# A change to a kernel

A Trainium2 kernel in Tile. Each change is traced through the code before it is run; then its result is given, and at the end why.

## The inputs

From the reference program:

~~~python
D_MODEL = 1024
BATCH = 1
SEQ = 256
DEPTH = 2
GRID_W = 64
CTX_LEN = 256
N_MIXERS = 4
D_FF = -(-8 * D_MODEL // (3 * 256)) * 256
DEEPNORM_ALPHA = (2 * DEPTH) ** 0.25
DEEPNORM_BETA = (8 * DEPTH) ** -0.25
LN_EPS = 1e-5
RMS_EPS = 1e-6
ROPE_BASE = 10000.0
CHUNK = 64
NEG_INF = -1e30
RET_HEADS = 4
RET_DK = D_MODEL // RET_HEADS
RET_DV = 2 * RET_DK
NA_HEADS = 16
NA_DH = D_MODEL // NA_HEADS
NA_WIN_ROWS = 8
NA_WIN_COLS = 16
NA_QBLOCK_W = 16
NA_BAND_W = NA_QBLOCK_W + NA_WIN_COLS
MLA_HEADS = 16
MLA_NOPE = 64
MLA_ROPE = 32
MLA_V = 64
MLA_Q_LORA = 512
MLA_KV_LORA = 256
MLA_QBLOCK = 128
HG_EXPAND = 128
HG_HEADS = D_MODEL // HG_EXPAND
HG_DI = D_MODEL // HG_HEADS
HG_FDIM = HG_HEADS * HG_EXPAND
kernel_name = 'hybrid_interleaved_flow_backbone'
_drawn_inputs = setup_inputs
def setup_inputs(seed: int = 0) -> dict:
    key = jax.random.key(seed)
    ks = iter(jax.random.split(key, 32))
    nrm = lambda shape, std: std * jax.random.normal(next(ks), shape, jnp.float32)
    D, F, beta = D_MODEL, D_FF, DEEPNORM_BETA
    ret_decay_base = jnp.log(-jnp.log1p(-(2.0 ** (-5.0 - jnp.arange(RET_HEADS, dtype=jnp.float32)))))
    return {
        'x': nrm((BATCH, SEQ, D), 1.0),
        'c': nrm((BATCH, D), 1.0),
        'ctx': nrm((BATCH, CTX_LEN, D), 1.0),
        'c_ctx': nrm((D,), 1.0),
        'ada_w': nrm((DEPTH, D, 6 * D), D ** -0.5),
        'ada_b': nrm((DEPTH, 6 * D), 0.01),
        'ln_g': 1.0 + nrm((DEPTH, 2, D), 0.01),
        'ln_b': nrm((DEPTH, 2, D), 0.01),
        'ffn_w13': nrm((DEPTH, D, 2 * F), D ** -0.5),
        'ffn_w2': nrm((DEPTH, F, D), beta * F ** -0.5),
        'ret_w_in': nrm((D, 2 * RET_HEADS * RET_DK + 2 * RET_HEADS * RET_DV), D ** -0.5),
        'ret_decay': ret_decay_base[None, :] + nrm((2, RET_HEADS), 0.01),
        'ret_w_out': nrm((RET_HEADS * RET_DV, D), beta * (RET_HEADS * RET_DV) ** -0.5),
        'na_w_qkv': nrm((D, 3 * NA_HEADS * NA_DH), D ** -0.5),
        'na_rpb': nrm((NA_HEADS, 2 * NA_WIN_ROWS - 1, 2 * NA_WIN_COLS - 1), 0.02),
        'na_w_out': nrm((NA_HEADS * NA_DH, D), beta * (NA_HEADS * NA_DH) ** -0.5),
        'mla_w_down': nrm((D, MLA_Q_LORA + MLA_KV_LORA + MLA_ROPE), D ** -0.5),
        'mla_q_norm': 1.0 + nrm((MLA_Q_LORA,), 0.01),
        'mla_kv_norm': 1.0 + nrm((MLA_KV_LORA,), 0.01),
        'mla_w_uq': nrm((MLA_Q_LORA, MLA_HEADS * (MLA_NOPE + MLA_ROPE)), MLA_Q_LORA ** -0.5),
        'mla_w_ukv': nrm((MLA_KV_LORA, MLA_HEADS * (MLA_NOPE + MLA_V)), MLA_KV_LORA ** -0.5),
        'mla_w_out': nrm((MLA_HEADS * MLA_V, D), beta * (MLA_HEADS * MLA_V) ** -0.5),
        'hg_w_in': nrm((D, 3 * HG_FDIM + 2 * HG_HEADS * HG_DI), D ** -0.5),
        'hg_lower_bounds': nrm((DEPTH, HG_FDIM), 0.1),
        'hg_norm_g': 1.0 + nrm((HG_DI,), 0.01),
        'hg_w_out': nrm((HG_HEADS * HG_DI, D), beta * (HG_HEADS * HG_DI) ** -0.5),
    }
def setup_inputs(seed=0):
    import zlib
    import numpy as np
    out = dict(_drawn_inputs(seed))
    spreads = {}
    factors = {'ada_b': 5.587, 'ln_g': 2.808, 'ln_b': 2.726, 'na_rpb': 64.0}
    for name, (base, spread) in spreads.items():
        noise = np.random.default_rng([zlib.crc32(name.encode()), seed]).standard_normal(out[name].shape)
        drawn = base * np.exp(spread * noise) if base else spread * noise
        out[name] = __import__('jax').numpy.asarray(drawn.astype(out[name].dtype))
    for name, factor in factors.items():
        out[name] = (out[name] * factor).astype(out[name].dtype)
    return out
~~~

## The kernel

This version passes the check below. Parts that the changes do not touch are left out, as marked.

~~~python
from contextlib import ExitStack
import concourse.bass as bass
import concourse.tile as tile
from concourse import mybir
from concourse.masks import make_identity
from concourse._compat import with_exitstack
F32 = mybir.dt.float32
F32R = mybir.dt.float32r
BF16 = mybir.dt.bfloat16
AF = mybir.ActivationFunctionType
ALU = mybir.AluOpType
PE, SP, DVE, POOL, ACT = (mybir.EngineType.PE, mybir.EngineType.SP, mybir.EngineType.DVE, mybir.EngineType.Pool,
                      mybir.EngineType.Activation)
DRAM = bass.MemoryType.DRAM
PSUM = bass.MemoryType.PSUM
P = 128
D = 1024
KT = D // P
NLAT = 256
NCTX = 256
NTOK = NLAT + NCTX
DFF = 2816
FT = DFF // P
HF = FT // 2
ALPHA = 4 ** 0.25
LN_EPS = 1e-5
RMS_EPS = 1e-6
RET_H = 4
NA_H = 16
UNIT = 1024
CTX_FIRST = (2, 3, 0, 1)
def n_units():
    ret = RET_H * (4 + 4 + 4 + 4)
    ffn = 2 * FT + FT
    na = 8 + 8 + 8 + 8
    return ret + ffn + na + ffn
@with_exitstack
def backbone(ctx: ExitStack, tc: tile.TileContext, wpack, adapack, cond, condcol, xT, xtok, adab, lncol, lnrow,
             decay, delta, rope, rpb, mask8, out):
    nc = tc.nc
    LOW, HIGH = dict(bufs=1, side="left"), dict(bufs=1, side="right")
    wsplit = ctx.enter_context(tc.tile_pool(name="wsplit", **LOW))
    atp = ctx.enter_context(tc.tile_pool(name="atp", **LOW))
    const = ctx.enter_context(tc.tile_pool(name="const", **HIGH))
    wst = ctx.enter_context(tc.tile_pool(name="wst", **HIGH))
    act = ctx.enter_context(tc.tile_pool(name="act", **HIGH))
    psum = ctx.enter_context(tc.tile_pool(name="psum", bufs=8, space=PSUM))
    dram = ctx.enter_context(tc.tile_pool(name="dram", bufs=1, space=DRAM))
    class Phase:
        def __init__(self, name, *stationary):
            self.name, self.stationary = name, stationary
        def __enter__(self):
            self.stack = ExitStack()
            self.lo = self.stack.enter_context(tc.tile_pool(name=self.name + "_lo", **LOW))
            self.hi = self.stack.enter_context(tc.tile_pool(name=self.name, **HIGH))
            return self
        def __exit__(self, *e):
            self.stack.close()
        def tile(self, shape, dtype, tag=None, name=None, **kw):
            pool = self.lo if (tag or name).startswith(self.stationary) else self.hi
            return pool.tile(shape, dtype, tag=tag or "", name=name, **kw)
    def bank(name):
        return psum.tile([P, 512], F32, tag="bank", name=name)
    class Stream:
        BUFS = 5
        def __init__(self):
            self.raw = {}
            self.units = {}
            self.place = {}
            self.on_pool = set()
            self.ahead = self.BUFS - 1
            self.loaded = self.split = self.used = 0
            self.total = n_units()
        def more(self, pool, n, until):
            for i, u in enumerate(range(self.split, until)):
                if i % (self.BUFS + n) < n:
                    self.place[u] = (pool, "xhi", "xlo", n)
            self.ahead = self.BUFS - 1 + n
        def load_to(self, n):
            n = min(n, self.total)
            while self.loaded < n:
                i = self.loaded
                t = wst.tile([P, UNIT], F32, tag="raw", name=f"raw{i}", bufs=3)
                nc.sync.dma_start(t, wpack[i])
                self.raw[i] = t
                self.loaded += 1
        def split_to(self, n):
            n = min(n, self.total)
            while self.split < n:
# ... lines 90 to 93 left out
                hi = pool.tile([P, UNIT], F32R, tag=th, name=f"whi{u}", bufs=bufs)
                lo = pool.tile([P, UNIT], F32R, tag=tl, name=f"wlo{u}", bufs=bufs)
# ... lines 96 to 100 left out
        def next(self):
            self.split_to(self.used + self.ahead)
            self.load_to(self.split + 3)
            u = self.used
            self.used += 1
            ada.pump()
            return self.units.pop(u)
    stream = Stream()
    def mm3(o, s, m, start, stop):
        nc.tensor.matmul(o, s[0], m[0], start=start, stop=False)
        nc.tensor.matmul(o, s[0], m[1], start=False, stop=False)
        nc.tensor.matmul(o, s[1], m[0], start=False, stop=stop)
    def cut(pair, *idx):
        return pair[0][idx], pair[1][idx]
    def split_into(pair, src, lo_eng=None, src2=None):
        return (nc.scalar.copy(pair[0], src),
                (lo_eng or nc.vector).tensor_tensor(out=pair[1], in0=src, in1=pair[0].bitcast(F32), op=ALU.subtract))
    l0stack = ExitStack()
    l0 = l0stack.enter_context(tc.tile_pool(name="l0", **HIGH))
    condb = [(const, l0)[s].tile([P, D], F32, name=f"cond{s}") for s in range(2)]
    adab_sb = const.tile([P, 2, 48], F32, name="adab_sb")
    ccol = const.tile([P, KT], F32, name="ccol")
    chi = const.tile([P, KT], F32R, name="chi")
    clo = const.tile([P, KT], F32R, name="clo")
    def load_cond():
        nc.sync.dma_start(condb[0], cond[0:1, :].partition_broadcast(P))
        nc.sync.dma_start(ccol, condcol)
        nc.scalar.activation(ccol, ccol, AF.Silu)
        nc.scalar.activation(condb[0], condb[0], AF.Silu)
    def spread_cond():
        nc.vector.tensor_copy(out=chi, in_=ccol)
        nc.vector.tensor_tensor(out=clo, in0=ccol, in1=chi.bitcast(F32), op=ALU.subtract)
        for half in range(2):
            b = bank(f"cond_{half}")
            for i in range(4):
                k = 4 * half + i
                for n, c in enumerate((chi, clo)):
                    nc.tensor.matmul(b[:, i * P:i * P + P], c[:, k:k + 1].to_broadcast([P, P]), identr,
                                     start=i == 0 and n == 0, stop=i == 3 and n == 1)
            nc.scalar.copy(condb[1][:, half * 512:half * 512 + 512], b)
    def load_adab():
        nc.sync.dma_start(adab_sb, adab)
        for l in range(2):
            for g in (1, 4):
                sl = adab_sb[:, l, 8 * g:8 * g + 8]
                nc.gpsimd.tensor_scalar(out=sl, in0=sl, scalar1=1.0, scalar2=0.0, op0=ALU.add, op1=ALU.add)
    adacol = [[const.tile([P, 48], F32, name=f"ada{l}{s}") for s in range(2)] for l in range(2)]
    class Ada:
# ... lines 149 to 163 left out
        def load_to(self, n):
            while self.loaded < min(n, len(self.jobs)):
                i = self.loaded
                if i < 16 and i % 3:
                    t = self.extra(i)
                else:
                    t = wst.tile([P, D], F32, tag="adaraw", name=f"adaraw{i}", bufs=2)
                nc.sync.dma_start(t, adapack[i])
                self.tiles[i] = t
                self.loaded += 1
        def column(self, i, s):
            l, m, _ = self.jobs[i]
            self.load_to(i + 1)
            junk = wst.tile([P, D], BF16, tag="junk", name=f"junk{i}_{s}", bufs=1)
            nc.vector.tensor_tensor_reduce(
                out=junk, in0=self.tiles[i], in1=condb[s], scale=1.0, scalar=adab_sb[:, l, m:m + 1],
                op0=ALU.mult, op1=ALU.add, accum_out=adacol[l][s][:, m:m + 1])
        def run(self, n):
            while self.done < min(n, len(self.jobs)):
                for s in self.jobs[self.done][2]:
                    self.column(self.done, s)
                self.tiles.pop(self.done)
                self.done += 1
                if self.done in self.hooks:
                    self.hooks.pop(self.done)()
        RATES = ((48, 0.5), (64, 0.7), (96, 1.0))
        def pump(self):
            if self.done < 16:
                return
            self.credit += next((r for n, r in self.RATES if self.done < n), 1.0)
            while self.credit >= 1:
                self.credit -= 1
                self.run(self.done + 1)
    ada = Ada()
    ident = const.tile([P, P], F32, name="ident")
    make_identity(nc, ident)
    identr = const.tile([P, P], F32R, name="identr")
    nc.gpsimd.tensor_copy(out=identr, in_=ident)
    mhalf = const.tile([P, 4], F32, name="mhalf")
    nc.gpsimd.memset(mhalf, -0.5)
    ones = const.tile([P, 1], F32, name="ones")
    nc.gpsimd.memset(ones, 1.0)
    lnc = const.tile([P, 4, 2, KT], F32, name="lnc")
    gscr = dram.tile([2, 2, 2, D], F32, name="gscr")
    gateb = {}
    def load_gate(l, g, s):
        scr = gscr[l, g, s]
        nc.sync.dma_start(scr.rearrange("(k p) -> p k", p=P), adacol[l][s][:, 8 * (3 * g + 2):8 * (3 * g + 2) + 8])
        t = (act, l0)[s].tile([P, D], F32, tag=f"gate{s}", name=f"gateb{l}{g}{s}")
        nc.sync.dma_start(t, scr.unsqueeze(0).partition_broadcast(P))
        gateb[(l, g, s)] = t
    lnrows = {}
    def load_ln(pool, tags, l, g, scale=True):
        r = []
        for i in range(2):
            hs = []
            for half in range(2):
                t = pool.tile([P, 512], F32, tag=tags[2 * i + half], name=f"ln{l}{g}{i}{half}")
                nc.sync.dma_start(t, lnrow[2 * l + g, i:i + 1, half * 512:half * 512 + 512].partition_broadcast(P))
                if scale:
                    nc.gpsimd.tensor_scalar(out=t, in0=t, scalar1=ALPHA, scalar2=0.0, op0=ALU.mult, op1=ALU.add)
                hs.append(t)
            r.append(hs)
        lnrows[(l, g)] = r
    aT = [(atp.tile([P, NTOK], F32R, name=f"aTh{k}"), atp.tile([P, NTOK], F32R, name=f"aTl{k}"))
          for k in range(KT)]
    z = [(act, l0)[t // 2].tile([P, D], F32, name=f"z{t}") for t in range(4)]
    def rms_pow(src, scale, eps, name, n=1):
        a = act.tile([P, n], F32, tag=f"pw_a{n}", name=f"pa_{name}", bufs=4)
        b = act.tile([P, n], F32, tag=f"pw_b{n}", name=f"pb_{name}", bufs=4)
        nc.gpsimd.tensor_scalar(out=a, in0=src, scalar1=scale, scalar2=eps, op0=ALU.mult, op1=ALU.add)
        nc.gpsimd.tensor_tensor(out=b, in0=a, in1=mhalf[:, 0:n], op=ALU.pow)
        return b
    with Phase("ret", "yTh", "yTl", "vh", "vl", "kh", "kl") as rp:
        cosT = rp.tile([P, NLAT], F32, name="cosT")
        sinT = rp.tile([P, NLAT], F32, name="sinT")
        dlt = rp.tile([P, 384], F32, tag="yTh2", name="dlt")
        lg = rp.tile([P, 8], F32, name="lg")
        Dt = {}
        dscr = dram.tile([RET_H, P, 2, 384], F32, name="dscr")
        qk_ps = [None] * 4
        v_ps = [None] * 4
        ada.extra = lambda i: rp.tile([P, D], F32, tag=("qh", "ql", "kh", "kl")[(i // 3 * 2 + i % 3 - 1) % 4],
                                      name=f"adaraw{i}")
        xts = {}
        lasts = []
        def load_x(kt):
            xts[kt] = rp.tile([P, NTOK], F32, tag=f"yT{'hl'[kt % 2]}{kt // 2 % 2}", name=f"xt{kt}")
            nc.sync.dma_start(xts[kt], xT[kt])
        DEC = 5
        WHOLE = 6
        ams = {}
        def low(kt):
            nc.vector.tensor_tensor(out=aT[kt][1], in0=ams[kt], in1=aT[kt][0].bitcast(F32), op=ALU.subtract)
        ORD = ("axw", "awx")
        REG = {PE, DVE, POOL, ACT, SP}
        region = tc.manual_schedule(engines=REG)
        region.__enter__()
        load_cond()
# ... lines 263 to 268 left out
        spread_cond()
        qk_ps = [bank(f"qk0_{f}") for f in range(4)]
        v_ps = [bank(f"v0_{t}") for t in range(4)]
        for kt in range(KT):
            if kt + 1 < KT:
# ... lines 274 to 280 left out
            am = ams[kt] = rp.tile([P, NTOK], F32, tag=f"v{'hl'[kt % 2]}{CTX_FIRST[kt // 2]}", name=f"am{kt}")
# ... lines 282 to 284 left out
            if split:
                u = (wsplit.tile([P, UNIT], F32R, tag="whi", name=f"whi{kt}", bufs=stream.BUFS),
                     wsplit.tile([P, UNIT], F32R, tag="wlo", name=f"wlo{kt}", bufs=stream.BUFS))
                nc.scalar.copy(u[0], raw)
            for s in range(2):
                sl = slice(s * NLAT, s * NLAT + NLAT)
                for i in (2 * kt, 2 * kt + 1):
                    ada.column(i, s)
# ... lines 293 to 296 left out
            ada.done += 2
            lasts.append(nc.scalar.copy(aT[kt][0], am))
            if split:
                nc.vector.tensor_tensor(out=u[1], in0=raw, in1=u[0].bitcast(F32), op=ALU.subtract)
                low(kt)
                for f in range(4):
                    mm3(qk_ps[f], cut(u, slice(None), slice(f * P, f * P + P)), aT[kt], False, kt == KT - 1)
                for t in CTX_FIRST:
                    mm3(v_ps[t], cut(aT[kt], slice(None), slice(t * P, t * P + P)), cut(u, slice(None), slice(512, 1024)),
                        False, kt == KT - 1)
            else:
                for s in range(2):
                    sl = slice(s * NLAT, s * NLAT + NLAT)
                    for f in range(4):
                        nc.tensor.matmul(qk_ps[f][:, sl], raw[:, f * P:f * P + P], am[:, sl],
                                         start=kt == 0 and s == 0, stop=False)
                    for t in range(2 * s, 2 * s + 2):
                        nc.tensor.matmul(v_ps[t], am[:, t * P:t * P + P], raw[:, 512:1024], start=kt == 0, stop=False)
        for kt in range(WHOLE):
            low(kt)
# ... lines 317 to 322 left out
        dp = [rp.tile([P, 384], F32, tag=tg, name=f"dp{i}") for i, tg in enumerate(("g2", "yTl2", "sqsum"))]
        lgw = rp.tile([P, 2, 8], F32, name="lgw")
        def decay_prep():
            nc.scalar.activation(lg, lg, AF.Exp)
            nc.gpsimd.tensor_scalar(out=lg, in0=lg, scalar1=-1.0, scalar2=0.0, op0=ALU.mult, op1=ALU.add)
            nc.gpsimd.tensor_scalar(out=lgw[:, 0], in0=lg, scalar1=256.0, scalar2=0.0, op0=ALU.mult, op1=ALU.add)
            nc.gpsimd.tensor_scalar(out=lgw[:, 1], in0=lg, scalar1=-1.0, scalar2=0.0, op0=ALU.mult, op1=ALU.add)
            nc.scalar.activation(dp[0], dlt, AF.Relu)
            nc.scalar.activation(dp[1], dlt, AF.Relu, scale=-1.0)
            nc.gpsimd.memset(dp[2], 1.0)
            nc.gpsimd.affine_select(out=dp[2], in_=dp[2], compare_op=ALU.not_equal, fill=2.0, base=-128,
                                    pattern=[[1, 384]], channel_multiplier=-1)
        def load_decay(h):
            Dt[h] = rp.tile([P, 2, 384], F32, tag="Dt", name=f"Dt{h}")
            nc.sync.dma_start(Dt[h], dscr[h])
        def decay_table(h):
            D_ = rp.tile([P, 2, 384], F32, tag="Dt", name=f"Dw{h}")
            e = [rp.tile([P, 384], F32, tag=f"yT{'hl'[i]}3", name=f"de{i}_{h}") for i in range(2)]
# ... lines 341 to 344 left out
            x = [rp.tile([P, 384], F32, tag=f"yT{'hl'[i]}3", name=f"dx{i}_{h}") for i in range(2)]
            for i, rate in enumerate((lg[:, h:h + 1], lgw[:, 1, 4 + h:5 + h])):
                nc.scalar.activation(x[i], dlt, AF.Exp, scale=rate, bias=lgw[:, 0, 4 * i + h:4 * i + h + 1])
            nc.gpsimd.tensor_tensor(out=D_[:, 0, :], in0=x[0], in1=x[1], op=ALU.add)
            if h:
                nc.sync.dma_start(dscr[h], D_)
# ... lines 351 to 361 left out
        def qk_evac(h, which, ps):
            f = rp.tile([P, 2, NTOK], F32, tag="qf", name=f"qf{h}{which}", bufs=1)
            scale = 1.0 / 16.0 if which == "q" else 1.0
            m = [rp.tile([P, NLAT], F32, tag=f"rm{i}", name=f"rm{i}_{h}{which}") for i in range(2)]
            x = [f[:, i, 0:NLAT] for i in range(2)]
            def times(o, i, table):
                nc.vector.scalar_tensor_tensor(out=o, in0=ps[i][:, 0:NLAT], scalar=scale, in1=table, op0=ALU.mult,
                                               op1=ALU.mult)
# ... lines 370 to 377 left out
            pr = (rp.tile([P, 2, NTOK], F32R, tag=f"{which}h", name=f"{which}h{h}"),
                  rp.tile([P, 2, NTOK], F32R, tag=f"{which}l", name=f"{which}l{h}"))
            split_into(pr, f)
            qk[(h, which)] = pr
        def v_evac(h, ps):
            for t in CTX_FIRST:
                pr = (rp.tile([P, 512], F32R, tag=f"vh{t}", name=f"vh{t}_{h}"),
                      rp.tile([P, 512], F32R, tag=f"vl{t}", name=f"vl{t}_{h}"))
                split_into(pr, ps[t])
                vv[(h, t)] = pr
        def proj_qk(h):
            for which in "qk":
                ps = []
                for i in range(2):
                    u = stream.next()
                    b = bank(f"{which}{h}_{i}")
                    for kt in range(KT):
                        mm3(b, cut(u, slice(None), slice(kt * P, kt * P + P)), aT[kt], kt == 0, kt == KT - 1)
                    ps.append(b)
                qk_evac(h, which, ps)
        def proj_rows(nm):
            ps = [bank(f"{nm}_{t}") for t in range(4)]
            for uu in range(4):
                u = stream.next()
                for t in range(4):
                    for i in range(2):
                        kt = 2 * uu + i
                        mm3(ps[t], cut(aT[kt], slice(None), slice(t * P, t * P + P)),
                            cut(u, slice(None), slice(i * 512, i * 512 + 512)), kt == 0, kt == KT - 1)
            return ps
        def proj_g(h):
            for i in range(4):
                u = stream.next()
                b = bank(f"g{h}_{i}")
                for kt in range(KT):
                    mm3(b, cut(u, slice(None), slice(kt * P, kt * P + P)), aT[kt], kt == 0, kt == KT - 1)
                g = rp.tile([P, NTOK], F32, tag=f"g{i}", name=f"g{i}_{h}")
                nc.scalar.activation(g, b, AF.Silu)
                gg[(h, i)] = g
        def scores(h):
            kp, qp = qk[(h, "k")], qk[(h, "q")]
            for st in CTX_FIRST:
# ... lines 420 to 424 left out
                pf = rp.tile([P, NTOK], F32, tag="pf", name=f"pf{h}_{st}", bufs=2)
# ... lines 426 to 432 left out
                if h < RET_H - 1:
                    pr = (rp.tile([P, n], F32R, tag=f"yTh{st}", name=f"ph{h}_{st}"),
                          rp.tile([P, n], F32R, tag=f"yTl{st}", name=f"pl{h}_{st}"))
# ... lines 436 to 441 left out
        def values(h):
            for i in range(4):
# ... lines 444 to 447 left out
                if i == 0:
                    acc = rp.tile([P, NTOK], F32, tag="sqsum", name=f"sqsum{h}")
                    nc.scalar.activation(acc, b, AF.Square)
                else:
                    sq = rp.tile([P, NTOK], F32, tag="pf", name=f"sq{h}_{i}", bufs=2)
# ... lines 453 to 456 left out
                pr = (rp.tile([P, NTOK], F32R, tag=f"yTh{i}", name=f"yTh{h}_{i}"),
                      rp.tile([P, NTOK], F32R, tag=f"yTl{i}", name=f"yTl{h}_{i}"))
# ... lines 459 to 461 left out
        def rms(h):
            b = bank(f"ss{h}")
            for t in range(4):
                nc.tensor.matmul(b[:, t:t + 1], sqsum[h][:, t * P:t * P + P], ones, start=t == 0, stop=t == 3)
            c = act.tile([P, 4], F32, tag="ss", name=f"ssq{h}")
            nc.vector.tensor_copy(c, b[:, 0:4])
            rstd[h] = rms_pow(c, 1.0 / 512.0, RMS_EPS, f"r{h}", 4)
        def out_half(h, half):
# ... lines 470 to 472 left out
            ps = {}
            def part(t, uu, i):
                k = 2 * uu + i
                mm3(ps[t], cut(yT[(h, k)], slice(None), slice(t * P, t * P + P)),
                    cut(us[uu], slice(None), slice(i * 512, i * 512 + 512)), k == 0, k == 3)
# ... lines 478 to 483 left out
        def head_add(h, t, cs, b, eng):
            t2 = act.tile([P, 512], F32, tag="t2", name=f"t2_{h}{t}{cs.start}", bufs=2)
            nc.vector.scalar_tensor_tensor(out=t2, in0=b, scalar=rstd[h][:, t:t + 1], in1=gateb[(0, 0, t // 2)][:, cs],
                                           op0=ALU.mult, op1=ALU.mult)
            eng.tensor_tensor(out=z[t][:, cs], in0=t2, in1=z[t][:, cs], op=ALU.add)
        T2, Z0, E1, E2, BA = 2, nc.vector, 2, 7, range(7)
        def out_last():
            us = [stream.next() for _ in range(4)]
            feed = Feed(lambda n, i, name: rp.tile([P, n], F32, tag=f"rm{i % 3}", name=name), 0, 0, (2, 3), nc.gpsimd, BA)
            banks = {}
            def products(t, half, ks=range(4)):
                if ks[0] == 0:
                    banks[(t, half)] = bank(f"w3_{half}_{t}")
                for k in ks:
                    mm3(banks[(t, half)], cut(yT[(3, k)], slice(None), slice(t * P, t * P + P)),
                        cut(us[2 * half + k // 2], slice(None), slice((k % 2) * 512, (k % 2) * 512 + 512)),
                        k == 0, k == 3)
            def add(t, half, st, eng):
                head_add(3, t, slice(half * 512, half * 512 + 512), banks[(t, half)], eng)
                st.part(half * 512, 512)
# ... lines 504 to 532 left out
        def gate_adds(l, g, t, parts, banks):
            t2s = []
            for c0, w in parts:
                t2 = act.tile([P, 512], F32, tag="t2", name=f"t2_{l}{g}{t}{c0}", bufs=2)[:, :w]
                nc.vector.tensor_tensor(out=t2, in0=banks[(t, c0)][:, :w], in1=gateb[(l, g, t // 2)][:, c0:c0 + w],
                                        op=ALU.mult)
                t2s.append(t2)
            for (c0, w), t2 in zip(parts, t2s):
                zz = z[t][:, c0:c0 + w]
                nc.vector.tensor_tensor(out=zz, in0=t2, in1=zz, op=ALU.add)
        def gate_add(l, g, t, cs, b, eng):
            t2 = act.tile([P, 512], F32, tag="t2", name=f"t2_{l}{g}{t}{cs.start}", bufs=2)[:, :cs.stop - cs.start]
            nc.vector.tensor_tensor(out=t2, in0=b, in1=gateb[(l, g, t // 2)][:, cs], op=ALU.mult)
            eng.tensor_tensor(out=z[t][:, cs], in0=t2, in1=z[t][:, cs], op=ALU.add)
        class Stats:
            def __init__(self, l, g, t, n):
                self.t, self.w, self.name = t, D // n, f"{l}{g}{t}"
                self.st = act.tile([P, n, 6], F32, tag=f"bst{n}", name=f"bst{l}{g}{t}", bufs=2)
            def part(self, c0, w):
                for c in range(c0, c0 + w, self.w):
                    nc.vector.bn_stats(self.st[:, c // self.w, :], z[self.t][:, c:c + self.w])
            def finish(self):
                mv = act.tile([P, 2], F32, tag="bmv", name=f"bmv{self.name}", bufs=4)
                nc.vector.bn_aggr(mv, self.st)
                return mv, rms_pow(mv[:, 1:2], 1.0, LN_EPS, f"n{self.name}")
        def normalise(t, mv, r):
            nc.vector.tensor_scalar(out=z[t], in0=z[t], scalar1=mv[:, 0:1], scalar2=r, op0=ALU.subtract, op1=ALU.mult)
        def normalise_act(t, mv, r):
            nc.scalar.activation(z[t], z[t], AF.Identity, bias=shift_of(mv, r, f"a{t}"), scale=r)
        def norm(l, g, t, last=False):
            st = Stats(l, g, t, 2)
            st.part(0, D)
            (normalise if last else normalise_act)(t, *st.finish())
        def shift_of(mv, r, name):
            m = act.tile([P, 1], F32, tag="nmr", name=f"nmr{name}", bufs=4)
            nc.gpsimd.tensor_scalar(out=m, in0=mv[:, 0:1], scalar1=-1.0, scalar2=r, op0=ALU.mult, op1=ALU.mult)
            return m
        def residual(l, g, t):
            gt, bt = lnrows[(l, g)]
            for half in range(2):
                zz = z[t][:, half * 512:half * 512 + 512]
                nc.gpsimd.tensor_tensor(out=zz, in0=zz, in1=gt[half], op=ALU.mult)
                nc.gpsimd.tensor_tensor(out=zz, in0=zz, in1=bt[half], op=ALU.add)
        affine = {}
        def make_affine(l, g, l2, g2, s):
            ab = act.tile([P, 2, KT], F32, tag=f"aff{s}", name=f"aff{l}{g}{s}")
            sh = adacol[l2][s][:, 24 * g2:24 * g2 + 8]
            sc = adacol[l2][s][:, 24 * g2 + 8:24 * g2 + 16]
            i = 2 * l + g
            nc.gpsimd.tensor_tensor(out=ab[:, 0, :], in0=lnc[:, i, 0, :], in1=sc, op=ALU.mult)
            nc.gpsimd.tensor_tensor(out=ab[:, 1, :], in0=lnc[:, i, 1, :], in1=sc, op=ALU.mult)
            nc.gpsimd.tensor_tensor(out=ab[:, 1, :], in0=ab[:, 1, :], in1=sh, op=ALU.add)
            affine[(l, g, s)] = ab
        def modulated(am, ab, kt, src, dst, by_act, lo_eng):
            a_, b_ = ab[:, 0, kt:kt + 1], ab[:, 1, kt:kt + 1]
            if by_act:
                nc.scalar.activation(am, src, AF.Identity, bias=b_, scale=a_)
                nc.scalar.copy(dst[0], am)
            else:
                nc.scalar.activation(dst[0], src, AF.Identity, bias=b_, scale=a_)
                nc.vector.tensor_scalar(out=am, in0=src, scalar1=a_, scalar2=b_, op0=ALU.mult, op1=ALU.add)
            return (lo_eng if by_act else nc.vector).tensor_tensor(out=dst[1], in0=am, in1=dst[0].bitcast(F32), op=ALU.subtract)
        class Feed:
            def __init__(self, fam, l, g, tiles, lo_eng=nc.vector, by_act=(1, 3, 5, 7)):
                self.by_act = by_act
                self.fam, self.l, self.g, self.tiles, self.lo_eng = fam, l, g, tiles, lo_eng
                self.w = P * len(tiles)
                self.per = 512 // self.w
                n = KT // self.per
                self.order = [q * self.per + i for p in range(0, n, 2) for i in range(self.per) for q in (p, p + 1)]
                self.banks = {}
            def transposes(self, half=None):
                for q in range(KT // self.per):
                    self.banks[q] = b = bank(f"T{self.l}{self.g}{self.tiles[0]}_{q}")
                    for i in range(self.per):
                        for n, t in enumerate(self.tiles):
                            c = i * self.w + n * P
                            kt = q * self.per + i
                            nc.tensor.transpose(b[:, c:c + P], z[t][:, kt * P:kt * P + P], ident)
            def evac(self, n):
                kt = self.order[n]
                i, c = kt % self.per, self.tiles[0] * P
                return modulated(self.fam(self.w, n, f"fam{self.l}{self.g}{self.tiles[0]}{kt}"),
                          affine[(self.l, self.g, self.tiles[0] // 2)], kt,
                          self.banks[kt // self.per][:, i * self.w:(i + 1) * self.w],
                          cut(aT[kt], slice(None), slice(c, c + self.w)), n in self.by_act, self.lo_eng)
            def all(self):
                self.transposes()
                for n in range(KT):
                    self.evac(n)
        def fam_of(pool, tag="fam", w=256, bufs=2):
            return lambda n, i, name: pool.tile([P, w], F32, tag=tag, name=name, bufs=bufs)[:, :n]
# ... lines 625 to 628 left out
        for t in CTX_FIRST:
            for half in range(2):
                cs = slice(half * 512, half * 512 + 512)
                xr = rp.tile([P, 512], F32, tag="pf", name=f"xr{t}{half}", bufs=2)
                nc.sync.dma_start(xr, xtok[t, :, cs])
                nc.gpsimd.tensor_scalar(out=z[t][:, cs], in0=xr, scalar1=ALPHA, scalar2=0.0, op0=ALU.mult, op1=ALU.add)
        ada.hooks[24] = lambda: [load_gate(0, 0, s) for s in range(2)]
        ada.hooks[40] = lambda: [make_affine(0, 0, 0, 1, s) for s in range(2)]
        for h in range(RET_H):
            scores(h)
            if h < 3:
                load_decay(h + 1)
                proj_qk(h + 1)
            else:
                out_half(2, 0)
            values(h)
            if h < 3:
                v_evac(h + 1, proj_rows(f"v{h + 1}"))
            else:
                out_half(2, 1)
            rms(h)
            if h < 3:
                proj_g(h + 1)
            if h < 2:
                out_half(h, 0)
                out_half(h, 1)
        region = out_last()
    with Phase("ffn", "hh", "hl") as fp:
        hid = [(fp.tile([P, 512], F32R, name=f"hh{j}"), fp.tile([P, 512], F32R, name=f"hl{j}")) for j in range(HF)]
        def hidden(l, j, us, c0, n, dst):
            b = [bank(f"f{l}_{j}_{i}_{c0}") for i in range(2)]
            for i in range(2):
                for kt in range(KT):
                    mm3(b[i][:, :n], cut(us[i], slice(None), slice(kt * P, kt * P + P)),
                        cut(aT[kt], slice(None), slice(c0, c0 + n)), kt == 0, kt == KT - 1)
            sg = fp.tile([P, 512], F32, tag="sg", name=f"sg{l}_{j}_{c0}", bufs=2)
            hf = fp.tile([P, 512], F32, tag="hf", name=f"hf{l}_{j}_{c0}", bufs=2)
            nc.scalar.activation(sg[:, :n], b[0][:, :n], AF.Silu)
            nc.vector.tensor_tensor(out=hf[:, :n], in0=b[1][:, :n], in1=sg[:, :n], op=ALU.mult)
            split_into(dst, hf[:, :n])
        def units(n):
            return [stream.next() for _ in range(n)]
        def hcols(j, c0, n):
            return cut(hid[j], slice(None), slice(c0, c0 + n))
        load_pending = []
        def mix0(part):
            js = list(range(HF))
            if part == 0:
                u0 = units(2)
                hidden(0, 0, u0, 256, 256, hcols(0, 256, 256))
                Feed(fam_of(fp), 0, 0, (0, 1)).all()
                u1 = units(2)
                hidden(0, 1, u1, 256, 256, hcols(1, 256, 256))
                region.__exit__(None, None, None)
                hidden(0, 0, u0, 0, 256, hcols(0, 0, 256))
                hidden(0, 1, u1, 0, 256, hcols(1, 0, 256))
                load_ln(fp, ("ln0", "ln1", "ln2", "ln3"), 0, 0)
                for t in CTX_FIRST:
                    residual(0, 0, t)
                js = js[2:]
            for j in js:
                hidden(0, HF * part + j, units(2), 0, 512, hid[j])
                if (part, j) == (0, 3):
                    for s in range(2):
                        gate_hook(0, 1, s)
            cur = {}
            def piece(half, k):
                n = half * HF + k
                if n // 2 not in cur:
                    cur[n // 2] = stream.next()
                return cut(cur[n // 2], slice(None), slice((n % 2) * 512, (n % 2) * 512 + 512))
            for half in range(2):
                cs = slice(half * 512, half * 512 + 512)
                ps = {t: bank(f"d{part}_{half}_{t}") for t in CTX_FIRST}
                tail = 7 if (part, half) == (1, 1) else 1
                groups = [[k] for k in range(HF - tail)] + [list(range(HF - tail, HF))]
                for grp in groups:
                    ms = [piece(half, k) for k in grp]
                    def products(t, n0=0, n1=len(grp)):
                        for k, m in list(zip(grp, ms))[n0:n1]:
                            mm3(ps[t], cut(hid[k], slice(None), slice(t * P, t * P + P)), m, k == 0, k == HF - 1)
                    if (part, half) == (1, 1) and grp[-1] == HF - 1:
                        return last_rows(products, ps)
                    for t in CTX_FIRST:
                        products(t)
                        if grp[-1] == HF - 1:
                            gate_add(0, 1, t, cs, ps[t], nc.vector if part else nc.gpsimd)
        def last_rows(products, ps):
            feed = Feed(fam_of(fp, "famc", 256, FB), 0, 1, (2, 3), nc.gpsimd, BB)
            region = tc.manual_schedule(engines={PE, DVE, POOL, ACT})
            for t in CTX_FIRST[:3]:
                st = Stats(0, 1, t, 2)
                st.part(0, 512)
                if t == 0:
                    st1 = Stats(0, 1, 1, 2)
                    st1.part(0, 512)
                    region.__enter__()
                products(t)
                gate_add(0, 1, t, slice(512, 1024), ps[t], nc.vector)
                st.part(512, 512)
                mr = st.finish()
                if t:
# ... lines 731 to 741 left out
            gate_add(0, 1, 1, slice(512, 1024), ps[1], nc.vector)
            st1.part(512, 512)
            mr = st1.finish()
            for n in range(E4, KT):
                feed.evac(n)
            normalise(1, *mr)
            return region
        def gate_hook(l, g, s):
            load_gate(l, g, s)
# ... lines 751 to 758 left out
    with Phase("na", "oTh", "oTl", "qs") as ap:
        load_ln(ap, ("pt00", "pt01", "pt10", "pt11"), 0, 1)
        mk = ap.tile([P, 256], F32, name="mk")
        nc.sync.dma_start(mk, mask8)
        vf = [ap.tile([P, D], F32, tag=f"vf{t}", name=f"vf{t}") for t in range(4)]
        oT = [(ap.tile([P, NLAT], F32R, name=f"oTh{j}"), ap.tile([P, NLAT], F32R, name=f"oTl{j}")) for j in range(KT)]
        bias = [ap.tile([P, 2, 512], F32, tag=f"bias{i}", name=f"bias{i}") for i in range(2)]
# ... lines 766 to 768 left out
        def load_bias(j):
            braw[j] = ap.tile([P, 2, 2, 256], F32, tag="braw", name=f"braw{j}")
            nc.sync.dma_start(braw[j], rpb[j])
            nc.gpsimd.tensor_scalar(out=braw[j], in0=braw[j], scalar1=8.0, scalar2=0.0, op0=ALU.mult, op1=ALU.add)
        def make_bias(j, eng=nc.gpsimd):
            raw = braw.pop(j)
            for hh in range(2):
                for qt in range(2):
                    eng.tensor_tensor(out=bias[hh][:, qt, 0:256], in0=raw[:, hh, qt, :], in1=mk, op=ALU.add)
        load_bias(0)
        make_bias(0)
        def v_rows(half, order, resident):
            cs = slice(half * 512, half * 512 + 512)
            ps = {}
            if resident:
                stream.ahead = 1
                us = [stream.next() for _ in range(4)]
                stream.ahead = stream.BUFS - 1
                feed = Feed(fam_of(ap, "pe", 512, 4), 0, 1, (0, 1))
# ... lines 788 to 816 left out
        def kq(j):
# ... lines 818 to 824 left out
            kh = ap.tile([P, 2, 512], F32R, tag="kh", name=f"kh_{j}", bufs=2)
            kl = ap.tile([P, 2, 512], F32R, tag="kl", name=f"kl_{j}", bufs=2)
            kh, kl = ([t[:, i, :] for i in range(2)] for t in (kh, kl))
            qs = [ap.tile([P, NLAT], F32R, tag=f"qs{i}", name=f"qs{i}_{j}", bufs=2) for i in range(2)]
            A, B = slice(0, 64), slice(64, 128)
            hi, lo = (ap.tile([P, UNIT], F32R, tag=f"st{n}", name=f"st{n}{j}") for n in "hl")
# ... lines 831 to 838 left out
        def na_scores(j):
            qs, kh, kl = stk.pop(j)
            sums = {}
            for hh in range(2):
                for qt in range(2):
# ... lines 844 to 847 left out
                    pe = ap.tile([P, 512], F32, tag="pe", name=f"pe{j}_{hh}{qt}", bufs=4)
                    nm = ap.tile([P, 1], F32, tag="nm", name=f"nm{j}_{hh}{qt}", bufs=4)
                    sm = ap.tile([P, 1], F32, tag="sm", name=f"sm{j}_{hh}{qt}", bufs=4)
# ... lines 851 to 858 left out
        def na_transposes(j):
            for hh in range(2):
                for kp in range(2):
# ... lines 862 to 867 left out
                    pt = ap.tile([P, 2, NLAT], F32, tag=f"pt{hh}{kp}", name=f"pt{j}_{hh}{kp}", bufs=1)
# ... lines 869 to 873 left out
        def na_products(j):
            b = bank(f"o1_{j}")
            for kk in range(4):
                for hh in range(2):
                    c = (2 * j + hh) * 64
                    nc.tensor.matmul(b[hh * 64:hh * 64 + 64, :NLAT], vf[kk][:, c:c + 64], pts[(hh, kk // 2)][:, kk % 2, :],
                                     start=kk == 0, stop=kk == 3)
            split_into(oT[j], b[:, :NLAT])
        wo = {}
        wps = {}
        def w_out(t, c0, w, kts, unit):
            if (t, c0) not in wps:
                wps[(t, c0)] = bank(f"wo_{t}_{c0}")
            for kt in kts:
                c = (kt % 2) * 512 + c0 % 512
                mm3(wps[(t, c0)][:, :w], cut(oT[kt], slice(None), slice(t * P, t * P + P)),
                    cut(unit(kt // 2), slice(None), slice(c, c + w)), kt == 0, kt == KT - 1)
        for u, tags in zip(range(4, 8), (("kh", "kl", 2), ("sth", "stl", 1), ("kh", "kl", 2), ("bias0", "bias1", 1))):
# ... lines 892 to 915 left out
        SA, SB, SC, SD = 6, 10, (9, 10, 11), 1
# ... lines 917 to 928 left out
        warm = ap.tile([P, 1], F32, name="warm")
        tc.keep_in_program_order(nc.scalar.activation(warm, mhalf[:, 0:1], AF.Silu))
        na_transposes(KT - 1)
        for t in range(2):
            w_out(t, 0, 512, range(6, 7), wo.__getitem__)
        us = [stream.next() for _ in range(4)]
        na_products(KT - 1)
        stream.ahead = stream.BUFS - 1
        stream.on_pool.update(first + n for n in SC)
        stream.split_to(first + 9)
        st0, st1 = Stats(1, 0, 0, 2), Stats(1, 0, 1, 4)
        def gated(t, st, c0, w):
            gate_adds(1, 0, t, ((c0, w),), wps)
            st.part(c0, w)
        w_out(0, 512, 512, range(EA), us.__getitem__)
        w_out(0, 0, 512, (7,), wo.__getitem__)
        w_out(0, 512, 512, range(EA, KT), us.__getitem__)
        w_out(1, 0, 512, (7,), wo.__getitem__)
        rest = ((512, 256), (768, 256))
        for c0, w in rest:
            w_out(1, c0, w, range(KT), us.__getitem__)
        gated(0, st0, 0, 512)
        stream.split_to(first + SB)
# ... lines 952 to 966 left out
    with Phase("ffn1", "h1h", "h1l") as fp:
        hid = [(fp.tile([P, NLAT], F32R, name=f"h1h{j}"), fp.tile([P, NLAT], F32R, name=f"h1l{j}")) for j in range(FT)]
        stream.ahead = 0
        us = units(4)
        stream.more(fp, 3, stream.total)
        hr = [bank(f"hr{t}") for t in range(2)]
        def hidden_rows(t, n0, n1):
            for n in range(n0, n1):
                kt = feed0.order[n]
                mm3(hr[t], cut(aT[kt], slice(None), slice(t * P, t * P + P)),
                    cut(us[kt // 2], slice(None), slice((kt % 2) * 512, (kt % 2) * 512 + 512)), n == 0, n == KT - 1)
        def gated_rows(t):
            sg = fp.tile([P, 256], F32, tag="sg", name=f"sgr{t}", bufs=2)
            hf = fp.tile([P, 256], F32, tag="hf", name=f"hfr{t}", bufs=2)
            nc.scalar.activation(sg, hr[t][:, 0:256], AF.Silu)
            nc.vector.tensor_tensor(out=hf, in0=hr[t][:, 256:512], in1=sg, op=ALU.mult)
            return hf
        def rows_to_hidden(t, hf):
            b = bank(f"hrT{t}")
            for j in range(2):
                nc.tensor.transpose(b[:, j * P:j * P + P], hf[:, j * P:j * P + P], ident)
            for j in range(2):
                split_into(cut(hid[j], slice(None), slice(t * P, t * P + P)), b[:, j * P:j * P + P])
        SPL = 2
        RX = 1
        feed1 = Feed(fam_of(fp), 1, 0, (1,), nc.gpsimd)
        hidden_rows(0, 0, 6)
        feed1.transposes()
        hidden_rows(0, 6, KT)
        for n in range(KT):
            last_pool = feed1.evac(n)
            if n == NG:
                hf0 = gated_rows(0)
            if n == SPL:
                stream.split_to(stream.used + 1)
        hidden_rows(1, 0, 3)
        rows_to_hidden(0, hf0)
        hidden_rows(1, 3, KT)
        hf1 = gated_rows(1)
        stream.split_to(stream.used + 3)
        if RX == 0:
            region.__exit__(None, None, None)
        for j in range(2, FT):
            hidden(1, j, units(2), 0, NLAT, hid[j])
            if j == 2:
                rows_to_hidden(1, hf1)
                if RX:
                    region.__exit__(None, None, None)
        load_gate(1, 1, 0)
        load_ln(fp, ("ln0", "ln1", "ln2", "ln3"), 1, 0)
        with tc.issue_after(last_pool.ins):
            for t in range(2):
                residual(1, 0, t)
        load_ln(fp, ("ln0", "ln1", "ln2", "ln3"), 1, 1, False)
        cols = {0: ((0, 512), (512, 512)), 1: ((0, 512), (512, 256), (768, 256))}
        ps = {(t, c): bank(f"e_{t}{c}") for t in range(2) for c, _ in cols[t]}
        LAST = FT - 6
        def down(t, c, w, kt, u):
            mm3(ps[(t, c)][:, :w], cut(hid[kt], slice(None), slice(t * P, t * P + P)), cut(u, slice(None), slice(c, c + w)),
                kt == 0, kt == FT - 1)
        for kt in range(LAST):
            u = stream.next()
            for t in range(2):
                for c, w in cols[t]:
                    down(t, c, w, kt, u)
        us = units(FT - LAST)
        gt, bt = lnrows[(1, 1)]
        for t in range(2):
            for c, w in cols[t]:
                for kt in range(LAST, FT):
                    down(t, c, w, kt, us[kt - LAST])
                gate_add(1, 1, t, slice(c, c + w), ps[(t, c)][:, :w], nc.vector)
            st = Stats(1, 1, t, 4)
            st.part(0, D)
            mv, r = st.finish()
            zz, w = z[t], (1024, 256)[t]
            m = shift_of(mv, r, f"11{t}")
            for c in range(0, w, 512):
# ... lines 1045 to 1047 left out
                nc.gpsimd.tensor_tensor(out=zz[:, cs], in0=zz[:, cs], in1=g_, op=ALU.mult)
                nc.gpsimd.tensor_tensor(out=zz[:, cs], in0=zz[:, cs], in1=b_, op=ALU.add)
                nc.scalar.dma_start(out[t * P:t * P + P, cs], zz[:, cs])
            if t == 0:
# ... lines 1052 to 1056 left out
            for cs, g_, b_ in pieces:
                nc.vector.scalar_tensor_tensor(out=zz[:, cs], in0=zz[:, cs], scalar=r, in1=b_,
                                               op0=ALU.mult, op1=ALU.add)
                nc.sync.dma_start(out[t * P:t * P + P, cs], zz[:, cs])
def _arrays(inp):
    import numpy as np
    f = lambda k: np.asarray(inp[k], dtype=np.float32)
    def stat(w):
        return w.reshape(-1, P, w.shape[1]).transpose(1, 0, 2).reshape(P, -1)
    units = []
    w = f("ret_w_in")
    wo = f("ret_w_out")
# ... lines 1069 to 1073 left out
    out_of = lambda h: [stat(wo[h * 512:h * 512 + 512, c:c + 512]) for c in (0, 512)]
    units += rows(np.concatenate([hq(0), hv(v, 0)], 1)) + cols(hv(g, 0))
    for h in range(3):
        units += cols(hq(h + 1)) + rows(hv(v, h + 1)) + cols(hv(g, h + 1))
        if h < 2:
            units += out_of(h)
    units += out_of(2) + out_of(3)
    def ffn_in(l, js):
        w13 = f("ffn_w13")[l]
        o = []
        for j in js:
            o += [stat(w13[:, j * P:j * P + P]), stat(w13[:, DFF + j * P:DFF + j * P + P])]
        return o
    w2 = f("ffn_w2")
    for part in range(2):
        units += ffn_in(0, range(part * HF, part * HF + HF))
        m = w2[0][part * HF * P:(part + 1) * HF * P]
        units += [stat(m[:, :512]), stat(m[:, 512:])]
    w = f("na_w_qkv")
    units += [stat(w[:, 2048:2560]), stat(w[:, 2560:3072])]
    wo = f("na_w_out")
    a = [stat(wo[:, :512]), stat(wo[:, 512:])]
    for j in range(KT):
        units += [stat(w[:, 1024 + j * P:1024 + j * P + P]), stat(w[:, j * P:j * P + P])]
    units += a
    w13 = f("ffn_w13")[1]
    units += [stat(np.concatenate([w13[:, :256], w13[:, DFF:DFF + 256]], 1))]
    units += ffn_in(1, range(2, FT)) + [stat(w2[1])]
    flat = np.concatenate(units, 1)
    n = n_units()
    assert flat.shape[1] == n * UNIT, (flat.shape, n * UNIT)
# ... lines 1105 to 1107 left out
    for kt in range(KT):
# ... lines 1109 to 1116 left out
    lncol = lnrow.reshape(4, 2, KT, P).transpose(3, 0, 1, 2)
    t = np.arange(NLAT)
    inv = 10000.0 ** (-np.arange(64) / 64.0)
    ang = np.concatenate([(t // 64)[:, None] * inv, (t % 64)[:, None] * inv], -1)
# ... lines 1121 to 1126 left out
    mask8 = np.tile(mask, (2, 4))
# ... lines 1128 to 1140 left out
def kernel(**inputs):
    import concourse.bacc as bacc
    from concourse.bass_utils import run_bass_kernel_spmd
    nc = bacc.Bacc("TRN2", target_bir_lowering=False, num_devices=1)
    arrays = _arrays(inputs)
    aps = {k: nc.dram_tensor(f"in_{k}", a.shape, F32, kind="ExternalInput").ap() for k, a in arrays.items()}
    out = nc.dram_tensor("out_0", (NLAT, D), F32, kind="ExternalOutput").ap()
    with tile.TileContext(nc, schedule_with_timeline_sim=True) as tc:
        backbone(tc, **aps, out=out)
    r = run_bass_kernel_spmd(nc, [{f"in_{k}": a for k, a in arrays.items()}], core_ids=[0])
    return r.results[0]["out_0"].reshape(1, NLAT, D)
~~~

## The check

Each version is built for the chip and then run in the instruction-level simulator with its race detector on. The run must end, and the outputs must be finite and agree with the reference within bounds. A version can fail by a data race, a semaphore race, a deadlock, NaN or inf, wrong values, a read of memory that it has not written, or a refusal by the build. The simulator fills memory that was never written with NaN and refuses most reads of bytes that still belong to an earlier tile. Tile gives a tile its slot at its first write; tiles of one tag take their slots in the order in which the code first writes them, while other ready work may be reordered; a deadlock over slots is found when the kernel is built.

## Change 1, to the kernel above

~~~diff
--- before.py
+++ after.py
@@ -225,8 +225,8 @@
                 hs.append(t)
             r.append(hs)
         lnrows[(l, g)] = r
-    aT = [(atp.tile([P, NTOK], F32R, name=f"aTh{k}"), atp.tile([P, NTOK], F32R, name=f"aTl{k}"))
-          for k in range(KT)]
+    aT2 = [atp.tile([P, 2, NTOK], F32R, name=f"aT{k}") for k in range(KT)]
+    aT = [(a[:, 0, :], a[:, 1, :]) for a in aT2]
     z = [(act, l0)[t // 2].tile([P, D], F32, name=f"z{t}") for t in range(4)]
     def rms_pow(src, scale, eps, name, n=1):
         a = act.tile([P, n], F32, tag=f"pw_a{n}", name=f"pa_{name}", bufs=4)
@@ -661,6 +661,24 @@
                 for kt in range(KT):
                     mm3(b[i][:, :n], cut(us[i], slice(None), slice(kt * P, kt * P + P)),
                         cut(aT[kt], slice(None), slice(c0, c0 + n)), kt == 0, kt == KT - 1)
+            return swiglu(l, j, b, c0, n, dst)
+        def hidden_latents(j, us, dst):
+            b = [bank(f"f1_{j}_{i}") for i in range(2)]
+            for i in range(2):
+                for kt in range(KT):
+                    st = cut(us[i], slice(None), slice(kt * P, kt * P + P))
+                    m = aT2[kt][:, :, 0:NLAT]
+                    nc.tensor.matmul(b[i].rearrange("p (a t) -> p a t", a=2), st[0], m, start=kt == 0, stop=False)
+                    nc.tensor.matmul(b[i][:, 0:NLAT], st[1], m[:, 0, :], start=False, stop=kt == KT - 1)
+            sums = []
+            for i in range(2):
+                part = fp.tile([P, NLAT], F32, tag="part", name=f"part{j}_{i}", bufs=2)
+                nc.scalar.copy(part, b[i][:, NLAT:])
+                x = fp.tile([P, NLAT], F32, tag="sum", name=f"sum{j}_{i}", bufs=3)
+                nc.vector.tensor_tensor(out=x, in0=b[i][:, 0:NLAT], in1=part, op=ALU.add)
+                sums.append(x)
+            swiglu(1, j, sums, 0, NLAT, dst)
+        def swiglu(l, j, b, c0, n, dst):
             sg = fp.tile([P, 512], F32, tag="sg", name=f"sg{l}_{j}_{c0}", bufs=2)
             hf = fp.tile([P, 512], F32, tag="hf", name=f"hf{l}_{j}_{c0}", bufs=2)
             nc.scalar.activation(sg[:, :n], b[0][:, :n], AF.Silu)
@@ -1007,7 +1025,7 @@
         if RX == 0:
             region.__exit__(None, None, None)
         for j in range(2, FT):
-            hidden(1, j, units(2), 0, NLAT, hid[j])
+            hidden_latents(j, units(2), hid[j])
             if j == 2:
                 rows_to_hidden(1, hf1)
                 if RX:
~~~

### Trace

1. The diff in order.
   - Hunk 1 replaces sixteen `atp` tiles `aTh{k}`/`aTl{k}` of [P, 512] F32R by eight tiles `aT{k}` of [P, 2, 512]. `aT[k]` becomes a pair of views of one tile.
   - Hunk 2 ends `hidden` with `return swiglu(...)`, and splits its tail into `swiglu`. It adds `hidden_latents`, which uses two PSUM banks per j and the new tags `part` (bufs=2) and `sum` (bufs=3), each [P, 256] F32, in `fp`.
   - Hunk 3 makes the loop over j = 2..21 in phase `ffn1` call `hidden_latents`.

2. Hunk 1, shapes. `a[:, 0, :]` is a two-dimensional [P, 512] view, so `cut(aT[kt], slice(None), slice(c, c + w))` still indexes two dimensions. `aT[kt][0].bitcast(F32)` now acts on a view, as `dst[0].bitcast(F32)` in `modulated` already does on the result of `cut`. Bytes: 8 × 4096 = 32768 per partition, against 16 × 2048 = 32768. Nothing grows here.

3. Hunk 1, order. The high and low halves now share a tile. Do they overlap? For k = 0 the high half is bytes 0..2047 of the row, the low half 2048..4095. Even a coarse tracker would only add edges from earlier to later instructions. The reads in `low` come after the copy into `aT[kt][0]`, so an edge there was needed already.

4. `hidden_latents`, matmuls. `m = aT2[kt][:, :, 0:NLAT]` is [P, 2, 256] with a step of 512 elements between the two blocks. The output view is [P, 2, 256] of one bank, 512 fp32, exactly 2 KiB. Dim 0 alone gives the partitions of both. The stationary slice is 128 columns.
   - kt = 0: the first matmul has start=True over all 512 columns, so columns 0..255 hold s0·hi and 256..511 hold s0·lo. The second, start=False, adds s1·hi into columns 0..255, whose bits the first has set.
   - kt = 4: both accumulate.
   - kt = 7: the same, with stop only on the second.

   Does the missing stop on columns 256..511 matter? The Trainium skill's PSUM page says that `last_mm` has no observable effect on hardware, and `rms` and `spread_cond` likewise set stop once on the final columns and read the rest.

5. `hidden_latents`, sums. `nc.scalar.copy(part, b[i][:, NLAT:])` brings 256 columns to SBUF. VectorE then adds `b[i][:, 0:NLAT]` and `part`: one PSUM input and one SBUF input, so there are not two PSUM inputs. The result is s0·hi + s1·hi + s0·lo, the same three products as `mm3`. `swiglu` reads `b[0][:, :n]` with n = 256 from tiles of 256 columns, within bounds. The products agree.

6. Slots. Per j, two `part` tiles and two `sum` tiles are first written. With three `sum` slots, j = 2 takes slots 0 and 1, j = 3 takes 2 and 0; slot 0 waits for the `Silu` of j = 2, which depends on nothing later. Two `part` slots rotate after each add. No cycle appears. The manual region that is still open at j = 2 runs its engines in code order, and these writes and reads are already ordered so.

7. Name binding. `hidden_latents` closes over `fp`, which the later `with Phase("ffn1", "h1h", "h1l") as fp` rebinds. So the new tiles belong to `ffn1`; neither `part` nor `sum` starts with `h1h` or `h1l`, so both go to the high side. `aT2` is bound in the enclosing function.

8. Does the growth fit? The new tags add 2 × 1024 + 3 × 1024 = 5120 bytes per partition to `ffn1`. The limit on trn2, by the Trainium skill's SBUF page, is 224 KiB less 16 KiB of descriptor scratch: about 208 KiB, 212992 bytes. Sum while `ffn1` is open, with small tiles rounded up to 32 bytes:
   - `wsplit`: `whi`, `wlo`, 5 × 4096 each: 40960.
   - `atp`: 32768.
   - `ffn1_lo`: 22 × 2 × 1024 = 45056.
   - `const`: cond0 4096, adab 384, ccol/chi/clo 96, four ada columns 768, ident and identr 1024, mhalf and ones 64, lnc 256: 6688.
   - `wst`: raw 3 × 4096, adaraw 2 × 4096, junk 2048: 22528.
   - `act`: gate0 4096, z0 and z1 8192, t2 4096, and the small tags (pw 512, ss 32, bst 320, bmv 128, nmr 128, aff 128) 1248: 17632.
   - `ffn1` high: sg 4096, hf 4096, fam 2048, ln0..ln3 8192, and xhi/xlo from `stream.more(fp, 3, ...)`, 3 × 2 × 4096 = 24576: 43008.

   Before the change: 118784 + 6688 + 22528 + 17632 + 43008 = 208640, which leaves 4352 bytes. After it: 213760, which is 768 bytes over.

9. Is the accounting sound? The same method on phase `ret`: low side 40960 + 32768 + yT 16384 + v 16384 + k 8192 = 114688; `const`, `wst`, `act` 46848; `l0` (cond1, gate1, z2, z3) 16384; `ret` high side: cosT, sinT 2048, lg and lgw 96, qh/ql 8192, Dt 3072, qf 4096, rm0..rm2 3072, g 8192, pf 4096, sqsum 2048 = 34912. The total is 212832, which fits under about 208 KiB. The passing kernel is thus consistent with the count and the limit.

10. Can anything shrink the `ffn1` total? `l0` was not counted, so its closing frees nothing more. `wst`, `act` and `const` are entered in the outer stack and stay open, so the idle `adaraw` and cond0 slots still count. The body of `split_to` is partly left out; the printed `bufs=bufs` with `self.place[u] = (pool, "xhi", "xlo", n)` gives three. Unseen lines could only add tiles.

11. Weighing. The arithmetic, bank use and ordering close. The space does not: `ffn1` needs 213760 bytes per partition against 212992. The remaining doubt is the exact allocator limit and rounding, since the excess is only 768 bytes. The forecast is a refusal by the build for lack of SBUF.

Verdict before the run: the build refuses it (chance of passing: 17 in 100).

### Result

The version was refused by the build.

~~~text
ValueError: Not enough space for pool "ffn1" with 47 kb per partition, max_allocated=0 in MemoryType.SB. There was 46.09375 kb per partition left
  Pool allocated at kernel.py:55
  line 1167, in kernel: backbone(tc, **aps, out=out)
~~~

## Trying a fix

Step 8 found this. Its 43008 plus 5120 bytes are the message's 47 kb, 48128 bytes; "left" is 46.09375 kb, 47200, so 928 are missing, not 768. The third `sum` slot costs 1024, while each j needs only two sums at once.

~~~diff
--- before.py
+++ after.py
@@ -675,5 +675,5 @@
                 part = fp.tile([P, NLAT], F32, tag="part", name=f"part{j}_{i}", bufs=2)
                 nc.scalar.copy(part, b[i][:, NLAT:])
-                x = fp.tile([P, NLAT], F32, tag="sum", name=f"sum{j}_{i}", bufs=3)
+                x = fp.tile([P, NLAT], F32, tag="sum", name=f"sum{j}_{i}", bufs=2)
                 nc.vector.tensor_tensor(out=x, in0=b[i][:, 0:NLAT], in1=part, op=ALU.add)
                 sums.append(x)
~~~

The pool drops to 47104 bytes, 46 kb, which fits with 96 bytes spare. With two slots, the first sum of the next j waits for the `Silu` of this j, and the second for its product; neither waits for anything later, so no cycle over slots appears. A fault hidden behind the refusal, in the two-block matmul view or the merged `aT2` tiles, remains possible, but steps 3 to 5 make one unlikely. Chance of passing: 88 in 100.

The patched version passed the check.

The run confirms that the pool fits once one 1024-byte slot is gone, and that two `sum` slots cause no deadlock or race in the check; the patched version was not run on a chip. The patch cures the fault for the check and keeps the two-block matmuls. It gives up a spare slot, so a next j's sum may wait for this j's reads. `part` with bufs=1 would save the same 1024 bytes.

## Why change 1 failed

A tag's slots take the size of its largest tile times its bufs, and all pools open at once must fit together. That is Tile's pool rule within the size of SBUF, and the build enforces it. Before the change, `ffn1` fitted only because its high-side tags left a few KiB unused; no printed line of the kernel guarded that margin.

On a chip. The build refuses this version, so no program exists and nothing reaches a chip.

The trace in hindsight. Step 8 decided it: its pool count agrees with the message to the byte. Two of its margins are false. "768 bytes over" should be 928, and "leaves 4352 bytes" should be 4192. The 160 bytes between are not pinned: a tile in left-out lines or a slightly lower limit would explain them. The fit in step 9 for `ret` rests on the same limit and on partly left-out lines, so its margin stays unconfirmed; were the 160 bytes in pools that both phases share, `ret` would fit exactly. Step 11 repeats the false margin in its 213760 against 212992, and its doubt about the exact limit is not settled. The refusal left the matmul, slot and ordering steps untested. The patched version keeps the lines of steps 2 to 5 and passed; step 6 was argued for three `sum` slots, and two also passed.

To carry over. When a change adds tags to a pool in a phase that nearly fills SBUF, multiply each tag's largest tile by its bufs and add up all open pools in bytes. Look also for tags with more slots than their tiles need at once.
